# A change to a kernel

A Trainium2 kernel in raw Bass. Each change is traced through the code before it is run; then its result is given, and at the end why.

## The inputs

From the reference program:

~~~python
D_MODEL = 1024
BATCH = 1
SEQ = 256
DEPTH = 2
DEC_BATCH = 8
DEC_SEQ = 1
PAST_LEN = 2048
PAGE_SIZE = 128
N_EVEN = (DEPTH + 1) // 2
N_ODD = DEPTH // 2
ALPHA = (2 * DEPTH) ** 0.25
BETA = (8 * DEPTH) ** -0.25
LN_EPS = 1e-5
MIX_WIDTH = D_MODEL
A_HEADS = 4
A_DK = 128
A_DV = 128
A_WIDTH = A_HEADS * A_DV
A_CHUNK = 64
B_WIDTH = MIX_WIDTH - A_WIDTH
POOL_SIZES = (2, 4, 8, 16)
B_GROUPS = len(POOL_SIZES)
B_GW = B_WIDTH // B_GROUPS
POOL_CTX = max(POOL_SIZES) - 1
IN_A_WIDTH = 2 * A_HEADS * A_DK + 2 * A_WIDTH + B_WIDTH
C_HEADS = 16
C_KV_HEADS = 2
C_GROUP = C_HEADS // C_KV_HEADS
C_HD = 64
WINDOW = 128
C_SCALE = C_HD ** -0.5
IN_C_WIDTH = (C_HEADS + 2 * C_KV_HEADS) * C_HD
N_MEM = 256
M_HEADS = 4
M_HD = D_MODEL // M_HEADS
M_SCALE = M_HD ** -0.5
PEER_HEADS = 8
N_KEYS = 128
N_EXPERTS = N_KEYS * N_KEYS
PEER_DQ = 256
PEER_TOPK = 16
PEER_BLOCK = 128
kernel_name = 'hybrid_hgrn2_pool_swa_peer_step'
F32 = jnp.float32
~~~

The reference program's inputs, by name, type and shape:

~~~text
x_prompt: float32 [1, 256, 1024]
x_sample: float32 [8, 1, 1024]
mem_prompt: float32 [1, 256, 1024]
state_hgrn: float32 [1, 8, 4, 128, 128]
state_pool: float32 [1, 8, 15, 512]
cache_swa_k: float32 [1, 8, 128, 2, 64]
cache_swa_v: float32 [1, 8, 128, 2, 64]
cache_mem_k: float32 [2, 8, 256, 4, 256]
cache_mem_v: float32 [2, 8, 256, 4, 256]
w_in_a: float32 [1, 1024, 2560]
hgrn_gamma: float32 [2, 512]
hgrn_norm_g: float32 [1, 512]
pool_w: float32 [1, 4, 128, 128]
pool_scale: float32 [1, 512]
w_out_a: float32 [1, 1024, 1024]
w_in_c: float32 [1, 1024, 1280]
attn_sinks: float32 [1, 16]
w_out_c: float32 [1, 1024, 1024]
mem_wq: float32 [2, 1024, 1024]
mem_wkv: float32 [2, 1024, 2048]
mem_wo: float32 [2, 1024, 1024]
peer_wq: float32 [2, 1024, 2048]
peer_subkeys: float32 [2, 8, 2, 128, 128]
peer_u: float32 [2, 16384, 1024]
peer_v: float32 [2, 16384, 1024]
ln_g: float32 [2, 3, 1024]
ln_b: float32 [2, 3, 1024]
~~~

## The kernel

This version passes the check below. Parts that the changes do not touch are left out, as marked.

~~~python
from contextlib import ExitStack
import concourse.bass as bass
from concourse import mybir
F32 = mybir.dt.float32
F32R = mybir.dt.float32r
F16 = mybir.dt.float16
U32 = mybir.dt.uint32
ALU = mybir.AluOpType
ACT = mybir.ActivationFunctionType
AX = mybir.AxisListType.X
P = 128
D = 1024
DC = D // P
TP = 256
TS = 8
T = TP + TS
TX = T + 2
LAYERS = 2
ALPHA = float((2 * LAYERS) ** 0.25)
# ... lines 20 to 22 left out
CHUNK = 64
LEVELS = tuple(1 << i for i in range(6))
POOL_SIZES = (2, 4, 8, 16)
CTX = 15
KV = 2
# ... lines 28 to 30 left out
MHD = 256
NMEM = 256
PH = 8
TOPK = 16
NKEYS = 128
LOWEST = -3.0e38
SLOTS = 4
# ... lines 38 to 46 left out
        step = Step(nc, io, top)
# ... lines 48 to 61 left out
class Step:
    def __init__(self, nc, io, top):
        self.nc, self.io = nc, io
        self.sb = lambda name, shape, dt=F32, ctx=top: ctx.enter_context(nc.sbuf_tensor(name, shape, dt))
        self.ring, self.ring_lo = self.pair("slab_ring", [P, SLOTS, D], "slab_ring_lo", [P, SLOTS, DC, P])
# ... lines 67 to 69 left out
        self.operand_at = (nc.sbuf_base + 31) // 32 * 32
        self.own, operand_hi = self.pair("sample_own_rows", [P, DC * T], "operand_hi", [P, DC, T])
        self.mixed, operand_lo = self.pair("mixed_T", [P, DC, T], "operand_lo", [P, DC, T])
# ... lines 73 to 78 stand in the diff
        self.product_done = nc.alloc_semaphore("projection_product_done")
        self.slab_hi_ready = nc.alloc_semaphore("projection_slab_hi_ready")
        self.slab_lo_ready = [nc.alloc_semaphore(f"projection_slab_lo{g}_ready") for g in range(2)]
        self.half_product_done = nc.alloc_semaphore("projection_half_product_done")
        self.split_number = {}
        self.mixed_split = (None, None)
        self.u_split = nc.alloc_semaphore("u_half_slab_split")
        self.u_product = nc.alloc_semaphore("u_half_product_done")
        self.v_split = nc.alloc_semaphore("v_half_slab_split")
        self.stored = nc.alloc_semaphore("outputs_stored")
        self.constants_ready = nc.alloc_semaphore("constants_ready")
        self.vector_done = nc.alloc_semaphore("vector_instruction_done")
        self.scalar_done = nc.alloc_semaphore("scalar_instruction_done")
        self.gpsimd_done = nc.alloc_semaphore("gpsimd_instruction_done")
# ... lines 93 to 95 left out
        self.hidden = nc.dram_tensor("decoded_hidden", (P, NKEYS * TS), F32, kind="Internal").ap()
        self.slabs = []
        kinds = {"projection": 0, "u": 0, "v": 0}
        for layer in range(LAYERS):
# ... lines 100 to 106 left out
        self.used = 0
        self.loaded = 0
    def pair(self, name, shape, name_r, shape_r, ctx=None):
        address = (self.nc.sbuf_base + 31) // 32 * 32
        one = self.sb(name, shape, ctx=ctx) if ctx else self.sb(name, shape)
        return one, self.nc.alloc_sbuf_tensor_at(name_r, shape_r, F32R, offset=address)
# ... lines 113 to 124 left out
    def sem(self, name):
        s = self.nc.alloc_semaphore(name)
        self.layer_sems.append(s)
        return s
    def link(self, engine, name, instruction, wait=True):
        sem = {"vector": self.vector_done, "scalar": self.scalar_done, "gpsimd": self.gpsimd_done}[name]
        self.count[name] += 1
        instruction.then_inc(sem, 1)
        if wait:
            engine.wait_ge(sem, self.count[name])
# ... lines 135 to 137 left out
    def slot_free(self, sp, n):
        if n < SLOTS:
            return
# ... lines 141 to 148 stand in the diff
            self.slot_free(sp, n)
            sp.dma_start(self.ring[:, n % SLOTS, :], src[k]).then_inc(self.slab_ready[n % SLOTS], 16)
        self.loaded = max(self.loaded, min(end, len(self.slabs)))
    def wait_slab(self, engine, n):
        engine.wait_ge(self.slab_ready[n % SLOTS], 16 * (n // SLOTS + 1))
    def slab(self, n):
        return self.ring[:, n % SLOTS, :].rearrange("p (c m) -> p c m", c=DC)
    def product_count(self, n):
        assert self.slabs[n][0] == "projection"
        return self.slabs[n][1] + 1
    def open_attention(self, layer, ctx):
        self.attention_at = (self.nc.sbuf_base + 31) // 32 * 32
        self.q = self.sb(f"query_T{layer}", [P, DC, T], ctx=ctx)
        self.mem_k = self.sb(f"mem_k_T{layer}", [P, DC, NMEM], ctx=ctx)
        self.mem_v = self.sb(f"mem_v{layer}", [P, NMEM // P, D], ctx=ctx)
    def open_caches(self, layer, ctx):
        self.cache = [self.sb(f"cache_k_T{layer}", [P, TS, DC, NMEM], ctx=ctx),
                      self.sb(f"cache_v{layer}", [P, TS, NMEM // P, D], ctx=ctx)]
# ... lines 167 to 172 left out
    def load_values(self, sp, layer, b, part):
        sp.dma_start(self.cache[1][:, b], self.io["cache_v"][layer, b]).then_inc(self.values_loaded[part], 16)
    def store_result(self):
        nc, io = self.nc, self.io
# ... lines 177 to 194 left out
def split_low(step, engine, n, halves):
    nc, k = step.nc, step.split_number[n]
    for g in halves:
        cs = slice(g * HC, (g + 1) * HC)
        engine.wait_ge(step.slab_hi_ready, 2 * k + g + 1)
        (nc.gpsimd if engine is nc.gpsimd else nc.vector).tensor_tensor(
            step.ring_lo[:, n % SLOTS, cs], step.slab(n)[:, cs], step.slab_hi[:, (k + 1) % 2, cs].bitcast(F32),
            ALU.subtract).then_inc(step.slab_lo_ready[g], 1)
def slabs_split(step, pool, n, halves=(0,)):
    for g in halves:
        pool.wait_ge(step.slab_lo_ready[g], step.split_number[n] + 1)
def product(step, pe, n, bank, s_part=None, operand=None, width=T, between=None, s_from=0, s_ahead=None):
    nc, k = step.nc, step.split_number[n]
    xh, xl = operand or step.operand
    wh, wl = step.slab_hi[:, (k + 1) % 2], step.ring_lo[:, n % SLOTS]
# ... lines 210 to 219 left out
        last = nc.tensor.matmul(out, wl[:, c, :], xh[:, c, :], start=False, stop=(c == DC - 1))
# ... lines 221 to 227 left out
class Fold:
    def __init__(self, step, layer, which, count, room, split=0, chunks=0, operand=None, first_bank=3, mixed=(None, None)):
        self.operand, self.first_bank = operand or step.operand, first_bank
        self.mixed_written, self.ahead_split = mixed
        self.step, self.layer, self.which, self.count, self.split, self.chunks = step, layer, which, count, split, chunks
        self.base = step.used
# ... lines 234 to 237 left out
        part = lambda n, k: room[:, n * T:(n + k) * T]
# ... lines 239 to 266 left out
        step, nc = self.step, self.step.nc
# ... lines 268 to 292 left out
    def scalar(self, act, result, scale, after, before_last=None):
        step, nc = self.step, self.step.nc
        hi = step.operand[0]
        if not self.split:
            split_high(step, act, self.base)
        for c in range(self.chunks, DC):
            if self.mixed_written is not None:
                act.wait_ge(self.mixed_written, 2 * c + 2)
            nc.scalar.activation(hi[:, c, :], step.mixed[:, c, :], ACT.Copy).then_inc(self.mixed_hi, 1)
# ... lines 302 to 305 left out
        for j in range(DC):
            split_high(step, act, self.base + j + 2)
            act.wait_ge(self.res, j + 1)
            nc.scalar.activation(step.later[:, 0, j, 0:T], step.x[:, j, :], ACT.Identity,
                                 scale=self.g(j)).then_inc(self.scaled_hi, 1)
# ... lines 311 to 313 left out
        def columns(k):
            act.wait_ge(step.product_done, step.product_count(self.query + k))
            nc.scalar.activation(self.columns[:, k, :], step.ps[:, self.bank(k), T:TX], ACT.Copy,
                                 scale=scale).then_inc(self.cols, 1)
# ... lines 318 to 349 left out
    def vector(self, dve, result, scale, after, ready=None):
        step, nc = self.step, self.step.nc
        hi, lo = step.operand
# ... lines 353 to 412 left out
    def gpsimd(self, pool):
        step, nc = self.step, self.step.nc
        x = step.x
        for j in range(DC + self.count):
            if j >= self.split:
                split_low(step, pool, self.base + j, (0,))
            c = j - 2
            if 1 <= c < DC - 1:
                pool.wait_ge(self.res, c + 1)
                if c >= 2:
                    pool.wait_ge(self.added, c - 1)
                nc.gpsimd.tensor_tensor(self.total, self.total if c >= 2 else x[:, 0, :], x[:, c, :],
                                        ALU.add).then_inc(self.added, 1)
        slabs_split(step, pool, self.query + self.count - 1)
# ... lines 427 to 429 left out
def attention_to_peer_query(step, layer, block):
    nc, io, ps = step.nc, step.io, step.ps
    L = f"_{layer}"
# ... lines 433 to 435 left out
    first = Fold(step, layer, 0, DC, cv[:].rearrange("p b m d -> p (b m d)"), 2, CHUNKS_AHEAD if layer % 2 else 0,
# ... lines 437 to 439 left out
    step.big = at("expert_activations", [P, NKEYS, T], 0)
# ... lines 441 to 445 left out
    hi = at("cross_operand_hi", [P, DC, T], keys_at, F32R)
    lo = step.operand[1]
# ... lines 448 to 452 left out
    scale = MHD ** -0.5
    nothing = lambda n: None
# ... lines 455 to 459 left out
    with ExitStack() as c1:
        room = step.squares[:].rearrange("p c t -> p (c t)")[:, 0:2 * D]
        two = (step.split_number[second.base] + 1) % 2
# ... lines 463 to 531 left out
        s_hi = step.sem("u_hi_ready" + L)
# ... lines 533 to 753 left out
        self.step, self.base, self.mem, self.bank_of = step, base, mem, bank
# ... lines 755 to 774 left out
        step, nc = self.step, self.step.nc
# ... lines 776 to 783 left out
        step, nc = self.step, self.step.nc
# ... lines 785 to 788 left out
def hgrn_pool_mixer(step, layer):
    nc, io, ps = step.nc, step.io, step.ps
    H4 = HEADS_A
    NP, NS = H4 * TP, H4 * TS
    base = step.used
    with ExitStack() as ctx:
# ... lines 795 to 821 left out
        NB = 3
# ... lines 823 to 839 left out
        def difference(dve, i):
            if i >= NB:
                dve.wait_ge(s_pd, 2 + i - NB + 1)
            half = LEVELS[i]
# ... lines 844 to 867 left out
        with ExitStack() as c1, nc.Block("mixer_in", no_gpsimd_drain=True) as block:
# ... lines 869 to 872 left out
            s_cp = step.sem("chunk_copied")
# ... lines 874 to 919 left out
            def _(pe):
                def first_product():
                    wh, wl = step.slab_hi[:, 1], step.ring_lo[:, base % SLOTS]
# ... lines 923 to 1064 left out
        base = step.used
        with ExitStack() as c1, nc.Block("mixer_attention", no_gpsimd_drain=True) as block:
# ... lines 1067 to 1340 left out
            def _(dve):
# ... lines 1342 to 1386 left out
                first = tiles(kd)[:, :, 0, :]
# ... lines 1388 to 1428 left out
CHUNKS_AHEAD = 6
def window_mixer(step, layer, block):
    nc, io, ps = step.nc, step.io, step.ps
    base = step.used
    with ExitStack() as ctx:
# ... lines 1434 to 1447 left out
        PAIRS = TS * KV
# ... lines 1449 to 1453 left out
        with ExitStack():
            s_cp = step.sem("window_chunk_copied")
# ... lines 1456 to 1501 left out
        base = step.used
        with ExitStack() as c1:
# ... lines 1504 to 1533 left out
            s_xc = step.sem("window_mixed_chunk_hi_ready")
# ... lines 1535 to 1781 left out
def peer(step, layer, block, query):
    nc, io, ps = step.nc, step.io, step.ps
    L = f"_{layer}"
    with ExitStack() as ctx:
        step.sb("room_of_expert_activations" + L, [P, NKEYS, T], ctx=ctx)
        big = step.big
# ... lines 1788 to 1799 left out
        over, step.layer_sems = step.layer_sems, []
# ... lines 1801 to 1812 left out
def peer_up(step, layer, block, big, qT, scratch, query_part, row_index, row_gate, ahead):
    nc, io, ps = step.nc, step.io, step.ps
    L = f"_{layer}"
    base = step.used
    ub = step.slabs[base][1]
    query, keys_ready, s_xl, s_hi, first_hi = query_part
# ... lines 1819 to 1829 left out
    NB = 3
    GBANKS = 5
    iota = ps[:, 7, 0:P]
    with ExitStack() as c1:
        step.sb("room_of_u_hi" + L, [P, 4, HC, P], ctx=c1)
        hi, first_v_lo = ahead[2:4]
# ... lines 1836 to 1863 left out
        s_wh = step.sem("first_w_hi_ready" + L)
        wh, wl = ahead[0:2]
# ... lines 1866 to 1880 left out
        def _(pool):
            def split(i, s, first=False):
                for g in range(2):
                    pool.wait_ge(s_hi, 2 * (SLOTS * i + s) + g + 1)
                    buf = (2 * s + g) % 4
                    part = first_hi if first and s < 2 else hi
# ... lines 1887 to 1896 left out
        def _(pe):
# ... lines 1898 to 1918 left out
            def up(i, s, first):
# ... lines 1920 to 1924 left out
                part = first_hi if first and s < 2 else hi
                bank = ps[:, s % 2, 0:T]
                for g in range(2):
                    pe.wait_ge(step.u_split, 2 * (ub + SLOTS * i + s) + g + 1)
                    buf = (2 * s + g) % 4
# ... lines 1930 to 1977 left out
        def _(act):
            def high(i, s, g):
                if g == 0:
                    act.wait_ge(step.slab_ready[s], ready(i))
                act.wait_ge(step.u_product, half_done(SLOTS * i + s - 2, g))
                buf = (2 * s + g) % 4
                nc.scalar.activation(hi[:, buf], step.slab(s)[:, g * HC:(g + 1) * HC, :], ACT.Copy).then_inc(s_hi, 1)
# ... lines 1985 to 2024 left out
            for n in range(PLAIN, NKEYS):
# ... lines 2026 to 2037 left out
                if n == NKEYS - 2:
                    act.wait_ge(s_ga, GROUPS)
                    nc.scalar.activation(wh[:], big[:, 0, 0:TP], ACT.Copy).then_inc(s_wh, 1)
                    step.wait_slab(act, base + NKEYS)
                    for g in range(2):
                        nc.scalar.activation(hi[:, g], step.slab(v_slot)[:, chunks_of(g), :], ACT.Copy).then_inc(s_vh, 1)
        @block.vector
        def _(dve):
            link = lambda ins, wait=True: step.link(dve, "vector", ins, wait)
            rest = take(2 * PH * P).rearrange("p (k n) -> p k n", n=P)
# ... lines 2048 to 2053 left out
            part = take(PH * TOPK, U32).rearrange("p (h n) -> p h n", h=PH)
            partf = take(PH * TOPK).rearrange("p (h n) -> p h n", h=PH)
            cand2 = rest.rearrange("p k n -> p (k n)").rearrange("p (h n) -> p h n", h=PH)
            def route(t, heads, score, chosen):
# ... lines 2058 to 2107 left out
                nc.vector.tensor_copy(partf[:, 0, 0:1], part[:, 0, 0:1]).then_inc(s_rt, 1)
# ... lines 2109 to 2117 left out
            for t, (w, heads) in enumerate(((pick[:, 0, 2, :], PH), (pick[:, 1, 2, :], PH), (pick_s[:, 2, :], 1))):
# ... lines 2119 to 2123 left out
                nc.vector.tensor_tensor(w, w, d.unsqueeze(2).to_broadcast([P, heads, TOPK]), ALU.mult).then_inc(s_w, 1)
# ... lines 2125 to 2174 left out
            for n in range(PLAIN, NKEYS):
                gated = GROUP * groups_before(n)
                if gated:
                    dve.wait_ge(s_g, n + 1)
                    nc.vector.tensor_tensor(big[:, n, 0:gated], gelu_part[:, (n - FIRST_GATED) % 2, 0:gated],
                                            big[:, n, 0:gated], ALU.mult).then_inc(s_wm, 1)
# ... lines 2181 to 2186 left out
                if n == NKEYS - 2:
                    dve.wait_ge(s_wh, 1)
                    nc.vector.tensor_tensor(wl[:], big[:, 0, 0:TP], wh[:].bitcast(F32), ALU.subtract)
                    for g in range(2):
                        dve.wait_ge(s_vh, g + 1)
                        nc.vector.tensor_tensor(first_v_lo[:, chunks_of(g), :], step.slab(v_slot)[:, chunks_of(g), :],
                                                hi[:, g].bitcast(F32), ALU.subtract).then_inc(step.v_split, 1)
    step.used += NKEYS
# ... lines 2195 to 2206 stand in the diff
    room = step.squares[:].rearrange("p c t -> p (c t)")
    dense = room[:, 0:NKEYS * TS]
    own = room[:, 1536:1536 + NG * 32].rearrange("p (j n) -> p j n", n=32)
# ... lines 2210 to 2213 left out
                       room[:, 2062 + 20 * t:2063 + 20 * t], room[:, 2063 + 20 * t:2064 + 20 * t])
    flat = big[:].rearrange("p n t -> p (n t)")
    z = [flat[:, 0:D], flat[:, D:2 * D], flat[0:TS, 2 * D:3 * D]]
# ... lines 2217 to 2223 stand in the diff
        w_at = (nc.sbuf_base + 31) // 32 * 32
        wh = step.sb("w_hi" + L, [P, 2, TP], F32R, ctx=c1)
        wl = step.sb("w_lo" + L, [P, 2, TP], F32R, ctx=c1)
        v_at = step.operand_at + (w_at - step.operand_at) % SAME_PLACE
# ... lines 2228 to 2234 stand in the diff
        s_dense = step.sem("decoded_hidden_copied" + L)
        s_out = step.sem("decoded_hidden_stored" + L)
        s_hid = step.sem("decoded_hidden_gathered" + L)
# ... lines 2238 to 2244 left out
        s_ys = step.sem("decoded_output_ready" + L)
        s_xt = step.sem("x_tokens_transposed" + L)
        s_xc = step.sem("x_tokens_copied" + L)
        s_std = step.sem("decoded_deviation_ready" + L)
        s_var = step.sem("decoded_variance_ready" + L)
        def token_round(r):
            t, g = r // 2, r % 2
            a, b = TOKEN_TILES[t]
# ... lines 2253 to 2270 stand in the diff
        @block.gpsimd
        def _(pool):
            pool.wait_ge(step.v_split, 2 * vb + 2)
# ... lines 2274 to 2280 left out
            pool.wait_ge(step.u_product, 2 * (step.slabs[base - 1][1] + 1))
            fetch(1)
            fetch(3)
            pool.wait_ge(s_y, 2)
# ... lines 2285 to 2288 left out
                nc.gpsimd.indirect_dma_start(hidden[:, j:j + 1], None, hidden_of,
                                             bass.IndirectOffsetOnAxis(row_index[:, 1, j:j + 1], 0)).then_inc(s_hid, 16)
            pool.wait_ge(s_val, 1)
# ... lines 2292 to 2312 stand in the diff
                    nc.scalar.activation(dense.rearrange("p (n t) -> p n t", t=TS), big[:, :, TP:T],
                                         ACT.Copy).then_inc(s_dense, 1)
                if n == SUM_FROM:
                    act.wait_ge(s_val, NG // NB)
                    for g in range(2):
                        nc.scalar.activation(got[:, 0, g * HALF:(g + 1) * HALF], ps[:, 6 + g, :], ACT.Copy).then_inc(s_part, 1)
                for r in range(6):
                    if n == TOKENS_AT[r] + 1:
# ... lines 2321 to 2350 stand in the diff
                                         axis=AX).then_inc(s_tab, 1)
                if n == OWN_AT:
                    dve.wait_ge(s_hid, 16 * NG)
# ... lines 2354 to 2357 left out
                    nc.vector.tensor_tensor(own[:, :, 0:TS], hidden.unsqueeze(2).to_broadcast([P, NG, TS]),
                                            token_of.unsqueeze(1).to_broadcast([P, NG, TS]), ALU.mult).then_inc(s_own, 1)
                if n == SUM_FROM + 5:
                    dve.wait_ge(s_xc, 6)
                    dve.wait_ge(s_ys, 1)
                    link = lambda ins: step.link(dve, "vector", ins)
# ... lines 2364 to 2392 stand in the diff
                        v_hi, v_lo, w_hi, w_lo = first_hi[:, half], first_lo[:, half], ahead[0][:], ahead[1][:]
                    else:
                        v_hi, v_lo, w_hi, w_lo = hi[:, buf, :], lo[:, buf, :], wh[:, b, :], wl[:, b, :]
                    for t in range(2):
# ... lines 2397 to 2404 stand in the diff
                    for q in range(NB):
                        if g == 0:
                            pe.wait_ge(s_got[q], 16 * (m + 1))
                        last = nc.tensor.matmul(ps[32 * q:32 * q + 32, 6 + g, :], own[:, NB * m + q, :],
                                                got[:, q, g * HALF:(g + 1) * HALF], start=(m == 0), stop=(m == NG // NB - 1))
                last.then_inc(s_val, 1)
            def add_groups():
                pe.wait_ge(s_part, 2)
                for g in range(2):
                    last = nc.tensor.matmul(ps[0:TS, (4, 6)[g], :], group_of, got[:, 0, g * HALF:(g + 1) * HALF],
                                            start=True, stop=True)
                last.then_inc(s_ys, 1)
            def token_transposes(r):
                t, g, a, b = token_round(r)
                if r:
                    pe.wait_ge(s_xc, r)
# ... lines 2421 to 2448 stand in the diff
                        last = nc.tensor.matmul(bank, wh[:, b, ts], lo[:, buf, :], start=False, stop=(n == NKEYS - 1))
                        if n == NKEYS - 1:
                            last.then_inc(norm.tile_done, 1)
            norm.tensor(pe)
    step.used += NKEYS
KEEP_BUSY = 14
TOKEN_TILES = ((0, P), (P, TP), (TP, T))
class TokenNorm:
    FIRST_BANK = 4
    def __init__(self, step, layer, z, small, next_slab):
        self.step, self.layer, self.z, self.small, self.next_slab = step, layer, z, small, next_slab
        self.sub = layer * 3 + 2
        HALF = D // 2
        self.halves = [slice(g * HALF, (g + 1) * HALF) for g in range(2)]
        L = f"_{layer}"
# ... lines 2464 to 2467 left out
        self.sums = step.sem("residual_half_ready" + L)
# ... lines 2469 to 2487 left out
        step = self.step
# ... lines 2489 to 2493 left out
    def vector(self, dve):
        step, nc, z = self.step, self.step.nc, self.z
        xh, xl = step.operand
        link = lambda ins: step.link(dve, "vector", ins)
        def residual(t):
# ... lines 2499 to 2506 stand in the diff
                dve.wait_ge(self.sums, 2 * t + g + 1)
                last = nc.vector.bn_stats(stats[:, 6 * g:6 * g + 6], z[t][:, self.halves[g]])
# ... lines 2509 to 2522 left out
        nc.vector.tensor_scalar(z[1][:, self.halves[0]], z[1][:, self.halves[0]], mv[:, 0:1], std, ALU.subtract,
                                ALU.mult).then_inc(self.normed_v, 1)
        def low(c):
            dve.wait_ge(self.hi_a, c + 1)
            nc.vector.tensor_tensor(xl[:, 2 * c + 1, :], step.x[:, 2 * c + 1, :], xh[:, 2 * c + 1, :].bitcast(F32),
                                    ALU.subtract).then_inc(self.lo_v, 1)
        for c in range(DC // 2):
            j = 2 * c + 1
            dve.wait_ge(self.turned, j + 1)
            nc.vector.tensor_scalar(step.x[:, j, :], self.bank(j), self.g(j), self.b(j), ALU.mult, ALU.add).then_inc(self.xv, 1)
# ... lines 2533 to 2539 left out
    def tensor(self, pe):
        step, nc, z = self.step, self.step.nc, self.z
# ... lines 2542 to 2556 left out
        pe.wait_ge(self.sums, 4)
# ... lines 2558 to 2569 left out
        wh, wl = step.slab_hi[:, (k + 1) % 2], step.ring_lo[:, n % SLOTS]
# ... lines 2571 to 2582 left out
    def scalar(self, act):
        step, nc, z = self.step, self.step.nc, self.z
# ... lines 2585 to 2589 left out
        def normed(t, halves):
            stats, mv, std, shift = self.small(t)
            act.wait_ge(self.shift, t + 1)
            for g in halves:
                half = z[t][:, self.halves[g]]
                nc.scalar.activation(half, half, ACT.Identity, scale=std, bias=shift).then_inc(self.normed_a, 1)
# ... lines 2596 to 2603 left out
        for c in range(DC // 2):
            j = 2 * c
            act.wait_ge(self.turned, j + 1)
            nc.scalar.activation(step.x[:, j, :], self.bank(j), ACT.Identity, scale=self.g(j), bias=self.b(j)).then_inc(self.xa, 1)
            if self.next_slab is not None:
                act.wait_ge(self.xv, c + 1)
                nc.scalar.activation(xh[:, j + 1, :], step.x[:, j + 1, :], ACT.Copy).then_inc(self.hi_a, 1)
    def gpsimd(self, pool):
        step, nc = self.step, self.step.nc
        xh, xl = step.operand
        if self.next_slab is None:
            return
        split_low(step, pool, self.next_slab, (0, 1))
        split_low(step, pool, self.next_slab + 1, (0, 1))
        for c in range(DC // 2):
            pool.wait_ge(self.hi_v, c + 1)
            nc.gpsimd.tensor_tensor(xl[:, 2 * c, :], step.x[:, 2 * c, :], xh[:, 2 * c, :].bitcast(F32),
                                    ALU.subtract).then_inc(self.lo_p, 1)
        pool.wait_ge(self.lo_p, DC // 2)
_PROJ_COUNTS = (20 + 16 + 8 + 8 + 8 + 16, 12 + 16 + 8 + 8 + 8 + 16)
_OUTS = {
# ... lines 2625 to 2629 left out
    "mem_k_out": (LAYERS, P, DC, NMEM), "mem_v_out": (LAYERS, P, NMEM // P, D),
# ... lines 2631 to 2653 left out
def kernel(**inputs):
# ... lines 2655 to 2660 left out
    def slabs(w):
# ... lines 2662 to 2677 left out
    part = [w[:, i * 512:(i + 1) * 512] for i in (0, 1, 3, 2, 4)]
    first = (part, [wc[:, :nq]] + dup)
    outs = (a["w_out_a"][0], a["w_out_c"][0])
    cols = []
    for layer in range(LAYERS):
# ... lines 2683 to 2700 left out
    io = {k: nc.dram_tensor(f"in_{k}", v.shape, F32, kind="ExternalInput").ap() for k, v in arrays.items()}
    for k, shape in _OUTS.items():
        io[k] = nc.dram_tensor(f"out_{k}", shape, F32, kind="ExternalOutput").ap()
# ... lines 2704 to 2721 left out
~~~

## The check

Each version is built for the chip and then run in the instruction-level simulator with its race detector on. The run must end, and the outputs must be finite and agree with the reference within bounds. A version can fail by a data race, a semaphore race, a deadlock, NaN or inf, wrong values, a read of memory that it has not written, or a refusal by the build. The simulator fills memory that was never written with NaN and refuses most reads of bytes that still belong to an earlier tile.

## Change 1, to the kernel above

~~~diff
--- before.py
+++ after.py
@@ -73,6 +73,7 @@
         self.operand = (operand_hi, operand_lo)
         self.operand_end = nc.sbuf_base
         self.later = None
+        self.squares_at = (nc.sbuf_base + 31) // 32 * 32
         self.squares, self.slab_hi = self.pair("squares", [P, DC, T], "slab_hi", [P, 2, DC, P])
         self.ps = top.enter_context(nc.psum_tensor("banks", [P, 8, 512], F32))
         self.slab_ready = [nc.alloc_semaphore(f"slab_ready{s}") for s in range(SLOTS)]
@@ -141,8 +142,10 @@
         kind, k = self.slabs[n - SLOTS][:2]
         if kind == "projection":
             sp.wait_ge(self.product_done, k + 1)
+        elif kind == "u":
+            sp.wait_ge(self.u_product, 2 * (k + 1))
         else:
-            sp.wait_ge(self.u_product if kind == "u" else self.v_split, 2 * (k + 1))
+            sp.wait_ge(self.v_split, 2 * (k // NKEYS * SINGLES + single(k % NKEYS) + 1))
     def load_until(self, sp, end):
         for n in range(self.loaded, min(end, len(self.slabs))):
             _, _, src, k = self.slabs[n]
@@ -2195,12 +2198,30 @@
     return s_g, s_wm
 FIRST_GATED = next(n for n in range(NKEYS) if groups_before(n))
 SAME_PLACE = 512
-OWN_AT, VALUES_AT, SUM_FROM, UNROLLED = 10, (12, 18), 22, 32
+OWN_AT, VALUES_AT, SUM_FROM = 10, (12, 18), 22
+DECODED_STD_AT, DECODED_NORM_AT = 30, 31
+PAIRS_FROM, PAIRS_END = 32, 124
+PAIRS = (PAIRS_END - PAIRS_FROM) // SLOTS
+SINGLES = NKEYS - 2 * PAIRS
+def in_pair(n):
+    return PAIRS_FROM <= n < PAIRS_END and n % SLOTS < 2
+def single(n):
+    assert not in_pair(n)
+    if n < PAIRS_FROM:
+        return n
+    if n >= PAIRS_END:
+        return n - 2 * PAIRS
+    return n - 2 * ((n - PAIRS_FROM) // SLOTS + 1)
+ACT_OF = {"a11": 0, "a12": 1, "a22": 2, "s3": 3, "s1": 4, "s2": 5, "s4": 6}
+VAL_OF = {"t1": 0, "t3": 1, "t2": 2, "t4": 3, "b11": 4, "b21": 5, "b22": 6}
+PAIR_PRODUCTS = (("a11", "b11", 4), ("a12", "b21", 0), ("s4", "b22", 1), ("s1", "t1", 5), ("s3", "t3", 7), ("s2", "t2", 6),
+                 ("a22", "t4", 2))
+PER_PAIR = len(PAIR_PRODUCTS)
 def peer_down(step, layer, block, big, row_index, row_gate, ahead, s_read, s_gated, over):
     nc, io, ps = step.nc, step.io, step.ps
     L = f"_{layer}"
     base = step.used
-    vb = step.slabs[base][1]
+    vb = layer * SINGLES
     HALF = D // 2
     NG = TOPK // 2
     NB = 4
@@ -2217,7 +2238,9 @@
     FREED = -(-3 * D // T)
     TOKENS_AT = (13, 16, 19, 21, 23, 25)
     norm = TokenNorm(step, layer, z, small, base + NKEYS if layer + 1 < LAYERS else None)
+    big_at = step.attention_at
     with ExitStack() as c1:
+        got_at = (nc.sbuf_base + 31) // 32 * 32
         got = step.sb("gathered_rows" + L, [P, NB, D], ctx=c1)
         first_hi = ahead[2][:, 0:2].rearrange("p b c m -> p (b c m)")
         first_lo = ahead[3][:].rearrange("p c m -> p (c m)")
@@ -2228,7 +2251,31 @@
         assert v_at + 2 * 4 * HALF * 4 <= step.operand_end
         hi, lo = (nc.alloc_sbuf_tensor_at(f"v_{name}" + L, [P, 4, HALF], F32R, offset=v_at + k * 4 * HALF * 4)
                   for k, name in enumerate(("hi", "lo")))
+        parts_at = step.squares_at
+        wp = nc.alloc_sbuf_tensor_at("pair_w_parts" + L, [P, 2, PER_PAIR, P], F32R, offset=parts_at)
+        ws = nc.alloc_sbuf_tensor_at("pair_w_sums" + L, [P, PER_PAIR, P], F32, offset=parts_at + PER_PAIR * P * 4)
+        low_at = got_at + (parts_at - got_at) % SAME_PLACE
+        assert low_at + PER_PAIR * HALF * 4 <= got_at + NB * D * 4
+        pair_lo = nc.alloc_sbuf_tensor_at("pair_v_lo" + L, [P, PER_PAIR, HALF], F32R, offset=low_at)
+        pair_sum = nc.alloc_sbuf_tensor_at("pair_v_sums" + L, [P, PER_PAIR, HALF], F32, offset=low_at)
+        high_at = big_at + 3 * D * 4
+        high_at += (parts_at - high_at) % SAME_PLACE
+        pair_hi = nc.alloc_sbuf_tensor_at("pair_v_hi" + L, [P, PER_PAIR, HALF], F32R, offset=high_at)
+        PASSED = -(-(high_at + PER_PAIR * HALF * 4 - big_at) // (4 * T))
         s_hi = step.sem("v_hi_ready" + L)
+        s_t13 = nc.alloc_semaphore("pair_value_sums_of_two_ready" + L)
+        s_t24 = nc.alloc_semaphore("pair_value_sums_of_more_ready" + L)
+        s_ws = nc.alloc_semaphore("pair_w_sums_ready" + L)
+        s_s2 = nc.alloc_semaphore("pair_w_sum_of_three_ready" + L)
+        s_pvh = nc.alloc_semaphore("pair_v_hi_ready" + L)
+        s_pvl = nc.alloc_semaphore("pair_v_lo_ready" + L)
+        s_pwh = nc.alloc_semaphore("pair_w_hi_ready" + L)
+        s_pwl = nc.alloc_semaphore("pair_w_lo_ready" + L)
+        s_q = nc.alloc_semaphore("pair_product_ready" + L)
+        s_q1c = nc.alloc_semaphore("pair_first_sum_copied" + L)
+        s_cv = nc.alloc_semaphore("pair_sums_added_vector" + L)
+        s_cp = nc.alloc_semaphore("pair_sums_added_gpsimd" + L)
+        pair_sems = [s_t13, s_t24, s_ws, s_s2, s_pvh, s_pvl, s_pwh, s_pwl, s_q, s_q1c, s_cv, s_cp]
         s_wh = step.sem("w_hi_ready" + L)
         s_wl = step.sem("w_lo_ready" + L)
         s_y = step.sem("down_half_product_ready" + L)
@@ -2253,18 +2300,21 @@
             return t, g, a, b
         @block.sync
         def _(sp):
-            def refill(i, s):
-                sp.wait_ge(step.v_split, 2 * (vb + SLOTS * i + s + 1 - SLOTS))
-                sp.dma_start(step.ring[:, s, :], io["v"][layer * P + SLOTS * i + s]).then_inc(step.slab_ready[s], 16)
-            for s in range(2):
-                refill(1, s)
+            def refill(n):
+                before = n - SLOTS
+                if in_pair(before):
+                    pair = (before - PAIRS_FROM) // SLOTS
+                    sp.wait_ge(s_pvl, 4 * pair + 2)
+                    sp.wait_ge(s_t24, 2 * pair + 1 + before % 2)
+                else:
+                    sp.wait_ge(step.v_split, 2 * (vb + single(before) + 1))
+                sp.dma_start(step.ring[:, n % SLOTS, :], io["v"][layer * P + n]).then_inc(step.slab_ready[n % SLOTS], 16)
+            for n in range(SLOTS, SLOTS + 2):
+                refill(n)
             sp.wait_ge(s_dense, 1)
             sp.dma_start(step.hidden, dense).then_inc(s_out, 16)
-            for s in range(2, SLOTS):
-                refill(1, s)
-            with sp.Fori(2, NKEYS // SLOTS) as i:
-                for s in range(SLOTS):
-                    refill(i, s)
+            for n in range(SLOTS + 2, NKEYS):
+                refill(n)
             step.loaded = base + NKEYS
             step.load_until(sp, base + NKEYS + SLOTS)
             norm.sync(sp)
@@ -2292,21 +2342,78 @@
             nc.clear_and_free_semaphores(over)
             for j in range(NB, NG):
                 fetch(j)
+            def sums_of_more(pair):
+                pool.wait_ge(s_t13, pair + 1)
+                if pair:
+                    pool.wait_ge(s_q, PER_PAIR * (pair - 1) + 6)
+                nc.gpsimd.tensor_tensor(pair_sum[:, 2, :], pair_sum[:, 1, :], step.ring[:, 0, 0:HALF], ALU.add).then_inc(s_t24, 1)
+                pool.wait_ge(s_t24, 2 * pair + 1)
+                if pair:
+                    pool.wait_ge(s_q, PER_PAIR * pair)
+                nc.gpsimd.tensor_tensor(pair_sum[:, 3, :], pair_sum[:, 2, :], step.ring[:, 1, 0:HALF], ALU.add).then_inc(s_t24, 1)
+            def low(n):
+                k = single(n)
+                for g in range(2):
+                    pool.wait_ge(s_hi, 2 * k + g - 1)
+                    buf = (2 * k + g) % 4
+                    nc.gpsimd.tensor_tensor(lo[:, buf, :], step.ring[:, n % SLOTS, g * HALF:(g + 1) * HALF],
+                                            hi[:, buf, :].bitcast(F32), ALU.subtract).then_inc(step.v_split, 1)
+            pool.wait_ge(s_ys, 1)
+            for pair in range(PAIRS):
+                sums_of_more(pair)
+                if pair == 0:
+                    pool.wait_ge(step.v_split, 2 * (vb + single(PAIRS_FROM - 1) + 1))
+                for s in range(2, SLOTS):
+                    low(PAIRS_FROM + SLOTS * pair + s)
+            pool.wait_ge(s_cv, 2)
+            nc.gpsimd.tensor_tensor(z[1][:, 0:HALF], z[1][:, 0:HALF], pair_sum[:, 0, :], ALU.subtract).then_inc(s_cp, 1)
+            pool.wait_ge(s_cv, 3)
+            for t in range(2):
+                nc.gpsimd.tensor_tensor(z[t][:, HALF:D], z[t][:, HALF:D], pair_sum[:, 1, :], ALU.add).then_inc(s_cp, 1)
+            pool.wait_ge(s_cp, 3)
+            pool.wait_ge(s_cv, 5)
+            nc.clear_and_free_semaphores(pair_sems)
             norm.gpsimd(pool)
         @block.scalar
         def _(act):
-            def high(i, s, first):
-                n = SLOTS * i + s
-                act.wait_ge(step.slab_ready[s], 16 * (base // SLOTS + 1) + 16 * i)
+            def high(n):
+                s, k = n % SLOTS, single(n)
+                step.wait_slab(act, base + n)
                 for g in range(2):
-                    if not (first and s < 2):
-                        act.wait_ge(s_y, 2 * n + g - 3)
+                    if k >= 2:
+                        act.wait_ge(s_y, 2 * k + g - 3)
                     if g:
-                        nc.scalar.activation(wh[:, s % 2, :], big[:, n, 0:TP], ACT.Copy).then_inc(s_wh, 1)
-                    nc.scalar.activation(hi[:, (2 * s + g) % 4, :], step.ring[:, s, g * HALF:(g + 1) * HALF],
+                        nc.scalar.activation(wh[:, k % 2, :], big[:, n, 0:TP], ACT.Copy).then_inc(s_wh, 1)
+                    nc.scalar.activation(hi[:, (2 * k + g) % 4, :], step.ring[:, s, g * HALF:(g + 1) * HALF],
                                          ACT.Copy).then_inc(s_hi, 1)
-            for n in range(1, UNROLLED):
-                high(n // SLOTS, n % SLOTS, n < SLOTS)
+            def used(pair, k):
+                if pair:
+                    act.wait_ge(s_q, PER_PAIR * (pair - 1) + k)
+            def pair_high(pair):
+                n = PAIRS_FROM + SLOTS * pair
+                step.wait_slab(act, base + n)
+                used(pair, 1)
+                nc.scalar.activation(pair_hi[:, 4, :], step.ring[:, 0, 0:HALF], ACT.Copy).then_inc(s_pvh, 1)
+                step.wait_slab(act, base + n + 1)
+                used(pair, 3)
+                nc.scalar.activation(pair_hi[:, 5:7, :].rearrange("p b f -> p (b f)"), step.ring[:, 1, :],
+                                     ACT.Copy).then_inc(s_pvh, 1)
+                nc.scalar.activation(wp[:, 0, 0, :], big[:, n, 0:P], ACT.Copy).then_inc(s_pwh, 1)
+                used(pair, PER_PAIR)
+                nc.scalar.activation(wp[:, 0, 1:3, :].rearrange("p b f -> p (b f)"), big[:, n + 1, 0:TP],
+                                     ACT.Copy).then_inc(s_pwh, 1)
+                act.wait_ge(s_t13, pair + 1)
+                nc.scalar.activation(pair_hi[:, 0:2, :].rearrange("p b f -> p (b f)"),
+                                     pair_sum[:, 0:2, :].rearrange("p b f -> p (b f)"), ACT.Copy).then_inc(s_pvh, 1)
+                act.wait_ge(s_ws, pair + 1)
+                nc.scalar.activation(wp[:, 0, 3:PER_PAIR, :].rearrange("p b f -> p (b f)"),
+                                     ws[:, 3:PER_PAIR, :].rearrange("p b f -> p (b f)"), ACT.Copy).then_inc(s_pwh, 1)
+            def pair_high_last(pair):
+                act.wait_ge(s_t24, 2 * pair + 2)
+                nc.scalar.activation(pair_hi[:, 2:4, :].rearrange("p b f -> p (b f)"),
+                                     pair_sum[:, 2:4, :].rearrange("p b f -> p (b f)"), ACT.Copy).then_inc(s_pvh, 1)
+            for n in range(1, PAIRS_FROM):
+                high(n)
                 if n == 1:
                     act.wait_ge(s_gated, NKEYS - FIRST_GATED)
                     act.wait_ge(s_read, NKEYS)
@@ -2321,30 +2428,81 @@
                         t, g, a, b = token_round(r)
                         act.wait_ge(s_xt, r + 1)
                         act.wait_ge(s_wl, FREED - 1)
-                        nc.scalar.activation(z[t][:, g * HALF:(g + 1) * HALF], ps[0:b - a, 5, :], ACT.Copy).then_inc(s_xc, 1)
-                if n == UNROLLED - 2:
+                        nc.scalar.activation(z[t][:, g * HALF:(g + 1) * HALF], ps[0:b - a, 5, :], ACT.Copy,
+                                             scale=ALPHA).then_inc(s_xc, 1)
+                if n == DECODED_STD_AT:
                     act.wait_ge(s_var, 1)
                     stats, mv, std, shift = small(2)
                     nc.scalar.activation(std[0:TS], mv[0:TS, 1:2], ACT.Sqrt, bias=step.eps[0:TS]).then_inc(s_std, 1)
-            with act.Fori(UNROLLED // SLOTS, NKEYS // SLOTS) as i:
-                for s in range(SLOTS):
-                    high(i, s, False)
+            act.wait_ge(s_ys, 1)
+            act.wait_ge(s_wl, PASSED)
+            for pair in range(PAIRS):
+                n = PAIRS_FROM + SLOTS * pair
+                pair_high(pair)
+                high(n + 2)
+                pair_high_last(pair)
+                high(n + 3)
+            act.wait_ge(s_q, PER_PAIR * PAIRS)
+            nc.scalar.activation(pair_sum[:, 2, :], ps[:, 4, :], ACT.Copy).then_inc(s_q1c, 1)
+            for n in range(PAIRS_END, NKEYS):
+                high(n)
             norm.scalar(act)
         @block.vector
         def _(dve):
-            def low(i, s):
-                n = SLOTS * i + s
+            def w_low(n):
+                k = single(n)
+                dve.wait_ge(s_wh, k)
+                nc.vector.tensor_tensor(wl[:, k % 2, :], big[:, n, 0:TP], wh[:, k % 2, :].bitcast(F32),
+                                        ALU.subtract).then_inc(s_wl, 1)
+            def low(n):
+                k = single(n)
                 for g in range(2):
                     if g:
-                        dve.wait_ge(s_wh, n)
-                        nc.vector.tensor_tensor(wl[:, s % 2, :], big[:, n, 0:TP], wh[:, s % 2, :].bitcast(F32),
-                                                ALU.subtract).then_inc(s_wl, 1)
-                    dve.wait_ge(s_hi, 2 * n + g - 1)
-                    buf = (2 * s + g) % 4
-                    nc.vector.tensor_tensor(lo[:, buf, :], step.ring[:, s, g * HALF:(g + 1) * HALF],
+                        w_low(n)
+                    dve.wait_ge(s_hi, 2 * k + g - 1)
+                    buf = (2 * k + g) % 4
+                    nc.vector.tensor_tensor(lo[:, buf, :], step.ring[:, n % SLOTS, g * HALF:(g + 1) * HALF],
                                             hi[:, buf, :].bitcast(F32), ALU.subtract).then_inc(step.v_split, 1)
-            for n in range(1, UNROLLED):
-                low(n // SLOTS, n % SLOTS)
+            def used(pair, k):
+                if pair:
+                    dve.wait_ge(s_q, PER_PAIR * (pair - 1) + k)
+            def pair_v_low(pair, k, blocks, source):
+                dve.wait_ge(s_pvh, 4 * pair + k + 1)
+                flat_of = lambda part: part[:, blocks, :].rearrange("p b f -> p (b f)")
+                nc.vector.tensor_tensor(flat_of(pair_lo), source, flat_of(pair_hi).bitcast(F32), ALU.subtract).then_inc(s_pvl, 1)
+            def pair_w_low(pair, k, blocks, source):
+                dve.wait_ge(s_pwh, 3 * pair + k + 1)
+                flat_of = lambda part: part[:, blocks, :].rearrange("p b f -> p (b f)")
+                nc.vector.tensor_tensor(flat_of(wp[:, 1]), source, flat_of(wp[:, 0]).bitcast(F32), ALU.subtract).then_inc(s_pwl, 1)
+            def pair_low(pair):
+                n = PAIRS_FROM + SLOTS * pair
+                two = slice(0, 2)
+                sums = lambda blocks: pair_sum[:, blocks, :].rearrange("p b f -> p (b f)")
+                pair_v_low(pair, 0, slice(4, 5), step.ring[:, 0, 0:HALF])
+                step.wait_slab(dve, base + n + 1)
+                used(pair, 5)
+                halves = step.ring[:, 0:2, :].rearrange("p s (g f) -> p (s g) f", g=2)
+                nc.vector.tensor_tensor(pair_sum[:, two, :], halves[:, 0:4:3, :],
+                                        halves[:, 1:2, :].to_broadcast([P, 2, HALF]), ALU.add).then_inc(s_t13, 1)
+                pair_v_low(pair, 1, slice(5, 7), step.ring[:, 1, :])
+                used(pair, 6)
+                a11, a21, a12, a22 = (big[:, n + s, t * P:(t + 1) * P] for s in range(2) for t in range(2))
+                nc.vector.tensor_tensor(ws[:, 3, :], a11, a21, ALU.subtract)
+                nc.vector.tensor_tensor(ws[:, 4, :], a22, a21, ALU.subtract).then_inc(s_s2, 1)
+                dve.wait_ge(s_s2, 2 * pair + 1)
+                nc.vector.tensor_tensor(ws[:, 5, :], a11, ws[:, 4, :], ALU.add).then_inc(s_s2, 1)
+                dve.wait_ge(s_s2, 2 * pair + 2)
+                nc.vector.tensor_tensor(ws[:, 6, :], a12, ws[:, 5, :], ALU.subtract).then_inc(s_ws, 1)
+                pair_w_low(pair, 0, slice(0, 1), big[:, n, 0:P])
+                pair_w_low(pair, 1, slice(1, 3), big[:, n + 1, 0:TP])
+                dve.wait_ge(s_t24, 2 * pair + 1)
+                pair_v_low(pair, 2, slice(0, 2), sums(slice(0, 2)))
+                pair_w_low(pair, 2, slice(3, PER_PAIR), ws[:, 3:PER_PAIR, :].rearrange("p b f -> p (b f)"))
+                w_low(n + 2)
+                pair_v_low(pair, 3, slice(2, 4), sums(slice(2, 4)))
+                w_low(n + 3)
+            for n in range(1, PAIRS_FROM):
+                low(n)
                 if n == 1:
                     nc.vector.reduce_sum(token_of, step.ident.rearrange("p (b t) -> p t b", t=TS), axis=AX)
                     nc.vector.reduce_sum(group_of, step.ident.rearrange("p (b t) -> p t b", t=32)[:, 0:TS, :],
@@ -2364,29 +2522,46 @@
                     stats, mv, std, shift = (part[0:TS] for part in small(2))
                     for g in range(2):
                         half = z[2][:, g * HALF:(g + 1) * HALF]
-                        link(nc.vector.scalar_tensor_tensor(out=half, in0=half, scalar=ALPHA, in1=ps[0:TS, (4, 6)[g], :],
-                                                            op0=ALU.mult, op1=ALU.add))
+                        link(nc.vector.tensor_tensor(half, half, ps[0:TS, (4, 6)[g], :], ALU.add))
                         last = nc.vector.bn_stats(stats[:, 6 * g:6 * g + 6], half)
                     link(last)
                     nc.vector.bn_aggr(mv, stats).then_inc(s_var, 1)
-                if n == UNROLLED - 1:
+                if n == DECODED_NORM_AT:
                     dve.wait_ge(s_std, 1)
                     link(nc.vector.reciprocal(std, std))
                     nc.vector.tensor_scalar(z[2], z[2], mv[:, 0:1], std, ALU.subtract, ALU.mult).then_inc(norm.decoded, 1)
-            with dve.Fori(UNROLLED // SLOTS, NKEYS // SLOTS) as i:
-                for s in range(SLOTS):
-                    low(i, s)
+            for pair in range(PAIRS):
+                pair_low(pair)
+            q1, q5, q6, q7 = (ps[:, k, :] for k in range(4, 8))
+            spread, rest = pair_sum[:, 0, :], pair_sum[:, 1, :]
+            add = lambda out, a, b, op, sem: nc.vector.tensor_tensor(out, a, b, op).then_inc(sem, 1)
+            dve.wait_ge(s_q, PER_PAIR * PAIRS)
+            add(z[0][:, 0:HALF], z[0][:, 0:HALF], q1, ALU.add, s_cv)
+            dve.wait_ge(s_q1c, 1)
+            add(spread, q6, pair_sum[:, 2, :], ALU.subtract, s_cv)
+            dve.wait_ge(s_cv, 2)
+            add(rest, spread, q5, ALU.subtract, s_cv)
+            dve.wait_ge(step.v_split, 2 * (vb + single(PAIRS_END - 1) + 1))
+            low(PAIRS_END)
+            dve.wait_ge(s_cp, 1)
+            add(z[1][:, 0:HALF], z[1][:, 0:HALF], q7, ALU.add, s_cv)
+            low(PAIRS_END + 1)
+            dve.wait_ge(s_cp, 3)
+            add(z[1][:, HALF:D], z[1][:, HALF:D], q7, ALU.subtract, s_cv)
+            for n in range(PAIRS_END + 2, NKEYS):
+                low(n)
+            dve.wait_ge(s_cv, 5)
             norm.vector(dve)
         @block.tensor
         def _(pe):
-            def down(i, s, first, final):
-                n = SLOTS * i + s
-                b = s % 2
+            def down(n):
+                k, first = single(n), n == 0
+                b = k % 2
                 if not first:
-                    pe.wait_ge(s_wl, n)
+                    pe.wait_ge(s_wl, k)
                 for g in range(2):
-                    pe.wait_ge(step.v_split, 2 * (vb + n) + g + 1)
-                    buf = (2 * s + g) % 4
+                    pe.wait_ge(step.v_split, 2 * (vb + k) + g + 1)
+                    buf = (2 * k + g) % 4
                     if first:
                         pe.wait_ge(s_read, NKEYS - 1 + g)
                         half = slice(g * HALF, (g + 1) * HALF)
@@ -2397,8 +2572,19 @@
                         bank, ts = ps[:, 2 * t + g, :], slice(t * P, (t + 1) * P)
                         nc.tensor.matmul(bank, w_hi[:, ts], v_hi, start=first, stop=False)
                         nc.tensor.matmul(bank, w_lo[:, ts], v_hi, start=False, stop=False)
-                        last = nc.tensor.matmul(bank, w_hi[:, ts], v_lo, start=False, stop=final)
+                        last = nc.tensor.matmul(bank, w_hi[:, ts], v_lo, start=False, stop=False)
                     last.then_inc(s_y, 1)
+            def down_pair(pair):
+                w_parts_of = {"a11": 1, "a12": 2, "a22": 2, "s1": 3, "s2": 3, "s3": 3, "s4": 3}
+                v_parts_of = {"b11": 1, "b21": 2, "b22": 2, "t1": 3, "t3": 3, "t2": 4, "t4": 4}
+                for w, v, k in PAIR_PRODUCTS:
+                    pe.wait_ge(s_pwl, 3 * pair + w_parts_of[w])
+                    pe.wait_ge(s_pvl, 4 * pair + v_parts_of[v])
+                    bank, a, b = ps[:, k, :], ACT_OF[w], VAL_OF[v]
+                    nc.tensor.matmul(bank, wp[:, 0, a, :], pair_hi[:, b, :], start=(k >= 4 and pair == 0), stop=False)
+                    nc.tensor.matmul(bank, wp[:, 1, a, :], pair_hi[:, b, :], start=False, stop=False)
+                    nc.tensor.matmul(bank, wp[:, 0, a, :], pair_lo[:, b, :], start=False,
+                                     stop=(k >= 4 and pair == PAIRS - 1)).then_inc(s_q, 1)
             def values(m):
                 pe.wait_ge(s_own, 1)
                 for g in range(2):
@@ -2421,28 +2607,31 @@
                 for k in range(HC):
                     last = nc.tensor.transpose(ps[0:b - a, 5, k * P:(k + 1) * P], step.x[:, g * HC + k, a:b], step.ident)
                 last.then_inc(s_xt, 1)
-            for n in range(UNROLLED):
-                down(n // SLOTS, n % SLOTS, n == 0, False)
+            for n in range(PAIRS_FROM):
+                down(n)
                 if n in VALUES_AT:
                     values(VALUES_AT.index(n))
                 if n == SUM_FROM + 1:
                     add_groups()
                 if n in TOKENS_AT:
                     token_transposes(TOKENS_AT.index(n))
-            with pe.Fori(UNROLLED // SLOTS, NKEYS // SLOTS - 1) as i:
-                for s in range(SLOTS):
-                    down(i, s, False, False)
-            for s in range(SLOTS - 2):
-                down(NKEYS // SLOTS - 1, s, False, False)
+            pe.wait_ge(s_var, 1)
+            for pair in range(PAIRS):
+                down_pair(pair)
+                for s in range(2, SLOTS):
+                    down(PAIRS_FROM + SLOTS * pair + s)
+            for n in range(PAIRS_END, NKEYS - 2):
+                down(n)
             for t in range(2):
                 for n in (NKEYS - 2, NKEYS - 1):
-                    b = n % 2
+                    k = single(n)
+                    b = k % 2
                     if t == 0:
-                        pe.wait_ge(s_wl, n)
+                        pe.wait_ge(s_wl, k)
                     for g in range(2):
                         if t == 0:
-                            pe.wait_ge(step.v_split, 2 * (vb + n) + g + 1)
-                        buf = (2 * n + g) % 4
+                            pe.wait_ge(step.v_split, 2 * (vb + k) + g + 1)
+                        buf = (2 * k + g) % 4
                         bank, ts = ps[:, 2 * t + g, :], slice(t * P, (t + 1) * P)
                         nc.tensor.matmul(bank, wh[:, b, ts], hi[:, buf, :], start=False, stop=False)
                         nc.tensor.matmul(bank, wl[:, b, ts], hi[:, buf, :], start=False, stop=False)
@@ -2499,8 +2688,7 @@
             for g in range(2):
                 dve.wait_ge(self.tile_done, 2 * t + g + 1)
                 half = z[t][:, self.halves[g]]
-                nc.vector.scalar_tensor_tensor(out=half, in0=half, scalar=ALPHA, in1=step.ps[:, 2 * t + g, :], op0=ALU.mult,
-                                               op1=ALU.add).then_inc(self.sums, 1)
+                nc.vector.tensor_tensor(half, half, step.ps[:, 2 * t + g, :], ALU.add).then_inc(self.sums, 1)
         def moments(t):
             stats, mv, std, shift = self.small(t)
             for g in range(2):
~~~

### Trace

1. Hunks in order.
- `Step`: records `squares_at`.
- `slot_free`: the v wait becomes `2 * (k // NKEYS * SINGLES + single(k % NKEYS) + 1)`.
- Constants: `PAIRS` = 92/4 = 23, `SINGLES` = 82, `PER_PAIR` = 7; pair banks 4, 0, 1, 5, 7, 6, 2.
- `vb = layer * SINGLES`; `big_at`, `got_at`.
- Aliases: `wp`, `ws` on `squares`; `pair_lo`, `pair_sum` on `got`; `pair_hi` on `big`; twelve semaphores.
- SP, Pool, ACT, DVE, PE: unrolled loops, pair steps, final sums into `z`, a clear of `pair_sems`.
- `ALPHA` moves into the ACT copy of `z`.

2. Counts. `single`: 31→31, 34→32, 35→33, 38→34, 123→77, 124→78, 127→81. `v_split` gains 164 a layer, matching `2 * vb`. After single k, `s_wh` and `s_wl` stand at k, `s_hi` at 2k, `s_y` at 2k+2. Per pair: `s_pvh` 4, `s_pvl` 4, `s_pwh` 3, `s_pwl` 3, `s_t24` 2, `s_s2` 2, `s_q` 7 (161 in all). `slot_free` sees k = 124..127, none paired. The slot shift assumes `base % SLOTS` = 0; 76, 204 and 68 all divide by 4.

3. Aliases. `wp` is 7168 B; `ws` starts at 3584, on `wp[:, 1]`, so `pair_w_low(2)` runs in place. `squares` holds 8448 B. `pair_lo` takes 14336 of 16384 B in `got`; the shift is under 512. `high_at - big_at` lies in 12288..12799, so `PASSED` = 26 (26624/1056 = 25.2; 27135/1056 = 25.7). ACT waits `s_wl >= PASSED`, runs `high(31)` earlier, and issued `s_dense`'s source copy at n = 1 long before. `z` ends at 12288, below `pair_hi`.

4. Are `squares` and `got` free at pair 0? `wp[:, 0]` covers floats 0..895 (`dense`), `wp[:, 1]` 896..1791 (`dense`, `own`). ACT waits `s_ys >= 1`, after `values`, which follows `s_own`, `s_hid` and the gather. The Pool wait on `s_out` before the gather is left out. DVE waited `s_ys` at n = 27, before any pair write; Pool adds `pool.wait_ge(s_ys, 1)`. The small statistics near float 2062 lie past 1791. The places of `hidden`, `token_of`, `group_of` are left out; their printed readers all precede `s_ys`.

5. Ring refill. Slot 0 of a pair has readers ACT `pair_hi[4]`, DVE `pair_v_low(0)`, the `s_t13` add and Pool's first add. `s_t24 >= 2*pair+1` covers Pool, which waited `s_t13`; `s_pvl >= 4*pair+2` covers both `pair_v_low` and, through `s_pvh`, ACT. Slot 1 waits `s_t24 >= 2*pair+2`. The `s_t13` add reads slot 0 after DVE waited `s_pvh`, which followed `wait_slab`. For 36: `s_pvl >= 2`, `s_t24 >= 1`; for 125: 90 and 46, both reached.

6. Reuse across pairs, product order 1 a11·b11, 2 a12·b21, 3 s4·b22, 4 s1·t1, 5 s3·t3, 6 s2·t2, 7 a22·t4.
- `pair_hi[4]`, `wp[0,0]`: `used(pair, 1)`; `pair_hi[5:7]`: `used(3)`; everything later on ACT: `used(7)`.
- `pair_lo[4]`, `[5:7]` inherit those waits through `s_pvh`.
- `pair_sum[0:2]`: `used(5)`; `ws[3:7]`: `used(6)` covers products 3 to 6.
- Pool blocks 2 and 3: `s_q` at +6 and +7.
- `pair_v_low(2)` overwrites t3 in place; Pool reads t3, and `dve.wait_ge(s_t24, 2 * pair + 1)` orders that.

7. Does `pair_v_low(3)` overwrite t2 under Pool's second add? It waits `s_pvh >= 4*pair+4`, from `pair_high_last`, which waited `s_t24 >= 2*pair+2`. That closes it. `ws[:, 3]` has no increment; the next DVE instruction increments `s_s2`, and `s_ws` comes two waits later. The passing `wl[:]` write is likewise unmarked, which decides nothing; the Trainium skill's "PSUM — Partial Sum Buffer" states the VectorE queue is strict FIFO, and no adjacent instruction reads `ws[:, 3]`.

8. Singles inside pairs. ACT `high(34)`, k = 32, waits `s_y >= 61, 62` (single 30). Pool `low` waits `s_hi >= 63, 64`, which carries ACT's `s_y` wait and `wait_slab`. DVE `w_low` waits `s_wh >= 32`, after `s_y >= 62`, freeing `wl[:, 0]`. `v_split` changes hands: Pool waits `2*(vb+32)` before its first increment, DVE waits `2*(vb+78)` before `low(124)`, so two engines never increment together.

9. Cycle? Pair 1: ACT `used(1, 7)` needs PE pair 0, which needs `s_pvl` 4 from `pair_high_last(0)`, needing `high(34)` (`s_y` 62, before the pair) and Pool's sums. DVE `w_low(34)` precedes `pair_v_low(3)` and needs only `high(34)`. `high(35)` needs single 31. `high(38)` needs PE `down(34)`, needing Pool `low(34)`, issued before `sums_of_more(1)`. Slab 34 refills on single 30. At the end, `s_q1c` needs 161 only; `s_cv` 2 → `s_cp` 1 → `s_cv` 3 → `s_cp` 3 → `s_cv` 4, 5. DVE's `rest` gives 3 before `s_cp` 1 is awaited. No loop forms.

10. Algebra. T1 = B12+B21's partner: `halves[:, 0:4:3]` = (B11, B22), plus B12: t1 = B11+B12, t3 = B22+B12. Pool: t2 = t3+B11, t4 = t2+B21. With s3 = a11−a21, s1 = a22−a21, s2 = a11+s1, s4 = a12−s2. These must be expanded.

11. Expansion. Q1 = a11B11, Q5 = s1t1, Q6 = s2t2, Q7 = s3t3; spread = Q6−Q1, rest = spread−Q5.
- C11 = a12B21 + Q1. Right.
- Q6−Q5 = a11t2 + s1(B22); rest = a11(B12+B22) + s1B22. C12 = s4B22 + rest = a12B22 − a11B22 − s1B22 + rest = a12B22 + a11B12. Right.
- C22 = rest − Q7 = a11t3 + s1B22 − a11t3 + a21t3 = a22B22 + a21B12. Right.
- C21 = a22t4 − spread + Q7. spread = a11t3 + (a22−a21)t2; −spread+Q7 = −a21t3 − a22t2 + a21t2 = a21B11 − a22t2; adding a22t4 gives a22B21 + a21B11. Right.
Slots match: `wp[1:3]` = a12, a22 from `big[:, n+1]`; `pair_hi[5:7]` = b21, b22.

12. PSUM. Banks 4 to 7 start at pair 0 after `pe.wait_ge(s_var, 1)`; DVE waited `s_xc` 6 and `s_ys` (after `s_part`) first, so banks 5, 6, 7 are released. Banks 0 to 2 continue with `start=False`. Could ACT's copy of bank 4 meet DVE's `q1` read? Both wait only `s_q >= 161`: `act.wait_ge(s_q, PER_PAIR * PAIRS)` then reads `ps[:, 4, :]`; `dve.wait_ge(s_q, PER_PAIR * PAIRS)` then `add(z[0]..., q1)`; `dve.wait_ge(s_q1c, 1)` comes only after that add. Before it, ACT passes `high(123)` (`s_y` for single 75) and DVE `w_low(123)`, waiting on ACT's `wh` copy; neither orders the two reads. The same page states that a ScalarE read and a VectorE read of one bank and quadrant collide. The two reads are unordered.

13. Remaining. `z[1]` halves alternate Pool and DVE through `s_cp` 1 and 3. `s_cv` waits at 2, 3, 5 have one incrementer. The clear follows `s_cp` 3 and `s_cv` 5, which follows `s_q1c`. DVE's later `dve.wait_ge(s_cv, 5)`, after `low(126)` and `low(127)`, is unordered with Pool's clear: `low(126)` waits on ACT and PE progress, so the clear probably lands first, leaving DVE waiting on a zero semaphore. Whether `clear_and_free_semaphores` defers the clear is not printed.

14. Weighing. The algebra, counts and reuse hold. Two faults stand: unordered ACT and DVE reads of bank 4, met first but read against read, which a detector may let go; and Pool's clear of `s_cv` against DVE's final wait, with no line ordering them. `s_cp` waits by DVE precede `s_cv` 4 and 5 and are safe. The clear is expected to be reported as a semaphore race, with a hang or the bank conflict as alternatives.

Verdict before the run: it fails with a semaphore race (chance of passing: 12 in 100).

### Result

The version failed with a data race.

~~~text
PsumBankConflict: PSUM bank conflict (core 0): Activation READ(banks) and the earlier DVE READ(banks) both use PSUM bank 4, partitions 0-31, and nothing orders them: the earlier instruction is DVE instruction #1806 and engine Activation is only synchronized with DVE instructions through #1804.
Prior Instruction I-13253 : DVE TensorTensor wait:S[pair_product_ready_0]>=161 out=[dt.float32@expert_activations_0_2279_set:[[33792, 128], [1, 512]]] in=[dt.float32@expert_activations_0_2279_set:[[33792, 128], [1, 512]], dt.float32@banks_set+2048:[[4096, 128], [1, 512]]] op=AluOpType.add  update:S[pair_sums_added_vector_0]++1
Current Instruction I-12320 : ACT Activation wait:S[pair_product_ready_0]>=161 out=[dt.float32@pair_v_sums_0_10770_set+1024:[[3584, 128], [1, 512]]] in=[dt.float32@banks_set+2048:[[4096, 128], [1, 512]], 0, 1, 0] func=ActivationFunctionType.Copy  update:S[pair_first_sum_copied_0]++1
~~~

## Trying a fix

Step 12 found this: instruction #1806 is the DVE add of `q1`; the Activation READ is the `s_q1c` copy. Both wait only for 161 and use bank 4. ACT must also wait for `s_cv` 1. Step 13's unordered clear of `s_cv` is mended too.

~~~diff
--- before.py
+++ after.py
@@ -2373,4 +2373,5 @@
             pool.wait_ge(s_cp, 3)
             pool.wait_ge(s_cv, 5)
+            pool.wait_ge(step.v_split, 2 * (vb + SINGLES))
             nc.clear_and_free_semaphores(pair_sems)
             norm.gpsimd(pool)
@@ -2444,4 +2445,5 @@
                 high(n + 3)
             act.wait_ge(s_q, PER_PAIR * PAIRS)
+            act.wait_ge(s_cv, 1)
             nc.scalar.activation(pair_sum[:, 2, :], ps[:, 4, :], ACT.Copy).then_inc(s_q1c, 1)
             for n in range(PAIRS_END, NKEYS):
@@ -2549,7 +2551,7 @@
             dve.wait_ge(s_cp, 3)
             add(z[1][:, HALF:D], z[1][:, HALF:D], q7, ALU.subtract, s_cv)
+            dve.wait_ge(s_cv, 5)
             for n in range(PAIRS_END + 2, NKEYS):
                 low(n)
-            dve.wait_ge(s_cv, 5)
             norm.vector(dve)
         @block.tensor
~~~

The copy now follows the first DVE add, and DVE raises `s_cv` to 2 only after `s_q1c`, so neither a loop nor a semaphore race arises. DVE waits for `s_cv` 5 before `low(126)` and `low(127)`, whose last `v_split` increment Pool awaits before the clear. The target is `2 * (vb + 82)`. The remaining risk is a second fault in the lines left out, likely around the norm or the reused memory. Chance of passing: 77 in 100.

The patched version passed the check.

The pass confirms that the two bank 4 reads were the reported fault and are now ordered by ACT's wait for `s_cv` 1. That cures it; the version was not run on a chip. The wait gives up the overlap of ACT's copy with the `q1` add. The moved DVE wait and Pool's wait for `v_split` order the clear of `s_cv` by the code, but no run tested them alone, so the pass does not prove that they were needed.

## Why change 1 failed

The rule comes from the Trainium skill's "PSUM — Partial Sum Buffer": two engines on one bank and quadrant at once collide, reads against reads included. A chip would be harmed when the reads overlap: status 1004 and mostly wrong data for the readers. Before the change these lines had no pair sums to fetch from bank 4, so ACT's copy and DVE's add of it did not exist.

The trace in hindsight. Step 12 found the cause, with both waits, the late `s_q1c` wait and the page's rule. Step 14 ranked it second: "met first but read against read, which a detector may let go". That assumed a detector that looks only for a write, against the page cited two steps earlier.

The printed code fixes the ranking. The clear needs `s_cv` at 5. The first `s_cv` increment is the add that reads `q1`, and the later ones need `s_q1c`, which comes from ACT's copy. Both unordered reads therefore precede the clear on every schedule.

Step 13's fault stands in the failing version's code: no printed line orders Pool's clear with `dve.wait_ge(s_cv, 5)`. No run shows its outcome alone.

The expansion in step 11 recounts correctly. Step 10's opening clause is garbled, and t1 = B11+B12 is the right form. Step 9's closing chain misplaces two links: `s_cv` 3 does not need `s_cp` 1, as the step's next sentence says, and `s_cv` 4 follows `dve.wait_ge(s_cp, 1)`, while only `s_cv` 5 follows `dve.wait_ge(s_cp, 3)`. Its finding that no loop forms still holds.

To carry over. When two of TensorE, ScalarE and VectorE access the same PSUM bank and quadrant, check that the code orders one access after the other's completion, even if both only read. Waiting for the same semaphore value does not order them. Of two unordered places, forecast the one whose instructions the other depends on.
